# A change to a kernel

A Trainium2 kernel in Tile. Each change is traced through the code before it is run; then its result is given, and at the end why.

## The inputs

From the reference program:

~~~python
D_MODEL = 1024
BATCH = 1
SEQ = 512
DEPTH = 2
F32 = jnp.float32
N_MIXERS = 4
N_META = 16
EXPAND = 2
D_INNER = EXPAND * D_MODEL
RMS_EPS = 1e-6
LN_EPS = 1e-5
ROPE_THETA = 10000.0
Q_BLOCK = 128
HY_SHORT = 3
HY_EMB = 33
HY_BANDS = (HY_EMB - 1) // 2
HY_HIDDEN = 64
HY_SHORT_DECAY_PCT = 0.3
HY_LONG_DECAY_PCT = 1.5
HY_DECAY_TARGET = 1e-2
HY_FILTER_EPS = 1e-6
DA_HEAD_DIM = 64
DA_V_DIM = 2 * DA_HEAD_DIM
DA_HEADS = D_INNER // DA_V_DIM
DA_QK = DA_HEADS * 2 * DA_HEAD_DIM
DA_NORM_EPS = 1e-5
GDN_HEAD_DIM = 128
GDN_V_HEADS = D_INNER // GDN_HEAD_DIM
GDN_K_HEADS = GDN_V_HEADS // 2
GDN_QK = GDN_K_HEADS * GDN_HEAD_DIM
GDN_SHORT = 3
GDN_CHUNK = 64
CF_WIDTH = 31
N_A = (DEPTH + 3) // N_MIXERS
N_B = (DEPTH + 2) // N_MIXERS
N_C = (DEPTH + 1) // N_MIXERS
N_D = DEPTH // N_MIXERS
kernel_name = "hybrid_bidir_interleaved_encoder"
~~~

The reference program's inputs, by name, type and shape:

~~~text
x: float32 [1, 512, 1024]
meta: float32 [16, 1024]
norm_pre: float32 [2, 1024]
norm_post: float32 [2, 1024]
hy_w_in: float32 [1, 1024, 8192]
hy_b_in: float32 [1, 8192]
hy_conv_w: float32 [1, 3, 6144]
hy_conv_b: float32 [1, 6144]
hy_f_w1: float32 [1, 33, 64]
hy_f_b1: float32 [1, 64]
hy_f_w2: float32 [1, 64, 64]
hy_f_b2: float32 [1, 64]
hy_f_w3: float32 [1, 64, 64]
hy_f_b3: float32 [1, 64]
hy_f_w4: float32 [1, 64, 4096]
hy_f_freq: float32 [1, 64]
hy_skip: float32 [1, 2048]
hy_w_out: float32 [1, 2048, 1024]
da_w_in: float32 [1, 1024, 8192]
da_lambda: float32 [1, 4, 64]
da_subln: float32 [1, 128]
da_w_out: float32 [1, 2048, 1024]
gdn_w_in: float32 [0, 1024, 6208]
gdn_conv_w: float32 [0, 3, 4096]
gdn_a_log: float32 [0, 2, 16]
gdn_dt_bias: float32 [0, 2, 16]
gdn_o_norm: float32 [0, 128]
gdn_w_out: float32 [0, 2048, 1024]
cf_w_in: float32 [0, 1024, 6144]
cf_b_in: float32 [0, 6144]
cf_dw_w: float32 [0, 31, 2048]
cf_dw_b: float32 [0, 2048]
cf_ln_g: float32 [0, 2048]
cf_ln_b: float32 [0, 2048]
cf_w_out: float32 [0, 2048, 1024]
cf_b_out: float32 [0, 1024]
~~~

## The kernel

This version passes the check below. Parts that the changes do not touch are left out, as marked.

~~~python
import math
from contextlib import ExitStack
import numpy as np
import concourse.bass as bass
import concourse.tile as tile
from concourse import mybir
from concourse.masks import make_identity
F32 = mybir.dt.float32
F32R = mybir.dt.float32r
I32 = mybir.dt.int32
AF = mybir.ActivationFunctionType
ALU = mybir.AluOpType
AX = mybir.AxisListType
PSUM = bass.MemoryType.PSUM
DRAM = bass.MemoryType.DRAM
P = 128
T = 528
TH = 264
META = 16
S = 512
D = 1024
E = 2048
KT = 8
NCH = 8
HEADS = 16
KB = 106
KTS = (106, 106, 106, 106, 104)
LAM_INIT = 0.8 - 0.6 * math.exp(-0.3 * 1)
NFFT = 1024
def shape_constants():
# ... lines 31 to 34 left out
    st = np.arange(16, dtype=f) / f(15)
# ... lines 36 to 49 left out
    def rot(tt):
        x = (np.asarray(tt) + 0.5)[:, None] * om
        s = np.where(np.asarray(tt) % 2 == 0, 1.0, -1.0)[:, None]
        return np.cos(x) + np.sin(x), (np.cos(x) - np.sin(x)) * s
    ev, od = np.arange(0, 256, 2), np.arange(1, 256, 2)
    neg = np.r_[np.arange(-16, 0, 2), np.arange(-15, 0, 2)]
    r = [rot(ev), rot(od)]
    vbas = np.stack([[r[q][k] for q in (0, 1)] for k in (0, 1)]).transpose(2, 0, 1, 3)
    rn = np.concatenate(rot(neg), axis=1)
# ... lines 59 to 66 left out
    rope = np.stack([np.tile(np.cos(ang), (4, 1)), np.tile(np.concatenate([-np.sin(ang), np.sin(ang)]), (2, 1))],
                    axis=1)
    c = dict(feat=feat, decay=decay, dtail=dtail, hbas=hbas, vbas=vbas, nbas=nbas, ibas=ibas, rope=rope)
    return {k: np.ascontiguousarray(v, dtype=f) for k, v in c.items()}
def lay_out(inp):
    a = {k: np.asarray(v) for k, v in inp.items()}
# ... lines 73 to 78 left out
    def mtiles(w, order):
        w4 = w.reshape(KT, P, -1, P).transpose(2, 1, 0, 3)
        return w4[order]
    order = []
    for c in range(NCH):
# ... lines 84 to 102 left out
    heads = lambda w: w.reshape(KT, P, HEADS, P).transpose(2, 1, 0, 3)
    d["w_k"] = heads(wi[:, E:2 * E])
    d["w_q"] = heads(wi[:, :E])
    d["w_z"] = heads(wi[:, 3 * E:])
# ... lines 107 to 110 left out
    d["w_out1"] = a["da_w_out"][0].reshape(16, P, D)
    return {k: np.ascontiguousarray(v) for k, v in d.items()}
def view(t, off, *dims, parts=None):
    pd = list(t.ap[0])
    if parts is not None:
        pd = [pd[0], parts]
    return bass.AP(tensor=t.tensor, offset=t.offset + off, ap=[pd] + [list(x) for x in dims])
class Filler:
    def __init__(self, trunk, items):
        self.trunk, self.items, self.at, self.step = trunk, items, 0, 0
        self.tiles, self.credit = {}, 0.0
    def fetch(self, i):
        if i < len(self.items) and i not in self.tiles:
            self.tiles[i] = [self.trunk.wtile(src) for src in self.items[i][0]]
    def one(self):
        i = self.at
        srcs, steps = self.items[i]
        if self.step == 0:
            self.fetch(i)
        cost, body = steps[self.step]
        body(self.tiles[i])
        self.step += 1
        if self.step == 1:
# ... lines 134 to 138 left out
    def run(self, us, until=None):
        self.credit += us
        end = len(self.items) if until is None else until
        while self.credit > 0 and self.at < end:
            self.one()
    def upto(self, end):
        while self.at < end:
            self.one()
        self.credit = min(self.credit, 0.0)
class Trunk:
    def __init__(self, ctx, tc, I, out, dbg=None):
        self.ctx, self.tc, self.nc, self.I, self.out, self.dbg = ctx, tc, tc.nc, I, out, dbg
        self.n = 0
    def name(self, s):
        self.n += 1
        return f"{s}_{self.n}"
    def tl(self, pool, shape, dt, tag, **kw):
        return pool.tile(shape, dt, tag=tag, name=self.name(tag), **kw)
    def load(self, dst, src):
        self.nc.sync.dma_start(dst, src)
    def copy_parts(self, dst, src):
        self.nc.sync.dma_start(dst.bitcast(F32), src.bitcast(F32))
    def hi(self, dst, src):
        self.nc.scalar.copy(dst, src)
    def lo(self, dst, src, hi, eng=None):
        (eng or self.nc.vector).tensor_tensor(dst, src, hi.bitcast(F32), op=ALU.subtract)
    def rsqrt(self, dst, src, scale, eps, n, rows=P):
        v, p = self.nc.vector, self.small
        a = self.tl(p, [P, 8], F32, "rs_a")[:rows, :n]
        y = self.tl(p, [P, 8], F32, "rs_y")[:rows, :n]
        q = self.tl(p, [P, 8], F32, "rs_q")[:rows, :n]
        v.tensor_scalar(a, src, scale, eps, op0=ALU.mult, op1=ALU.add)
        v.tensor_scalar(y.bitcast(I32), a.bitcast(I32), 1, None, op0=ALU.logical_shift_right)
        v.tensor_scalar(y.bitcast(I32), y.bitcast(I32), -1, 0x5F3759DF, op0=ALU.mult, op1=ALU.add)
        v.tensor_scalar(a, a, -0.5, None, op0=ALU.mult)
        for i in range(3):
            v.tensor_tensor(q, y, y, op=ALU.mult)
            v.tensor_tensor(q, q, a, op=ALU.mult)
            v.scalar_tensor_tensor(dst if i == 2 else y, q, 1.5, y, op0=ALU.add, op1=ALU.mult)
    def square(self, pool, part, src, k):
        if k < 2:
            part[k] = self.tl(pool, [P, TH], F32, "sqa", bufs=4)
            self.nc.scalar.activation(part[k], src, AF.Square)
        else:
            sq = self.tl(pool, [P, T], F32, "E", bufs=3)[:, :TH]
            self.nc.scalar.activation(sq, src, AF.Square)
            (self.nc.gpsimd if k % 2 else self.nc.vector).tensor_tensor(part[k % 2], part[k % 2], sq, op=ALU.add)
    def ss_close(self, part):
        nc = self.nc
        ps = self.tl(self.psB, [P, 512], F32, "b")
        for j in range(0, TH, P):
            m = min(P, TH - j)
            for i in (0, 1):
                nc.tensor.matmul(ps[:m, j // P:j // P + 1], part[i][:, j:j + m], self.ones[:, 0:1],
                                 start=i == 0, stop=i == 1)
        ss = self.tl(self.small, [P, 8], F32, "ss")
        nc.vector.memset(ss, 1.0)
        nc.vector.tensor_copy(ss[:, 0:2], ps[:, 0:2])
        nc.vector.tensor_copy(ss[:TH - 2 * P, 2:3], ps[:TH - 2 * P, 2:3])
        r = self.tl(self.small, [P, 8], F32, "rms")
        self.rsqrt(r[:, 0:3], ss[:, 0:3], 1.0 / D, 1e-6, 3)
        rb = self.tl(self.psB, [P, 512], F32, "b")
        for j in range(0, TH, P):
            m = min(P, TH - j)
            dg = self.tl(self.small, [P, P], F32, "diag", bufs=4)
            nc.vector.tensor_scalar(dg[:m, :m], self.ident[:m, :m], r[:m, j // P:j // P + 1], None, op0=ALU.mult)
            nc.tensor.matmul(rb[:, j:j + m], self.ones[:m, :], dg[:m, :m], start=True, stop=True)
        return rb
    def run(self):
        ctx, tc, nc, I = self.ctx, self.tc, self.nc, self.I
        pool = lambda name, **kw: ctx.enter_context(tc.tile_pool(name=name, **kw))
        self.psA = pool("psA", bufs=2, space=PSUM)
        self.psB = pool("psB", bufs=4, space=PSUM)
        self.cst = pool("cst", bufs=1)
        self.small = pool("small", bufs=2)
        self.wp = pool("wp", bufs=3)
# ... lines 215 to 231 left out
    def wtile(self, src, eng=None):
        raw = self.tl(self.wp, [P, 1024], F32, "wr", bufs=2)
        self.load(raw, src)
        h = self.tl(self.wp, [P, 1024], F32R, "wh")
        l = self.tl(self.wp, [P, 1024], F32R, "wl")
        self.hi(h, raw)
        self.lo(l, raw, h, eng)
        return h, l
    def project(self, ps, wt, first, part):
        te = self.nc.tensor
        wh, wl = wt
        for k in range(4 * part, 4 * part + 4):
            wk = slice(k * P, (k + 1) * P)
            for q, (w, x) in enumerate(((wh, self.xh), (wh, self.xl), (wl, self.xh))):
                st, sp = (k == 0 and q == 0), (k == KT - 1 and q == 2)
                if first:
                    te.matmul(ps, w[:, wk], x[:, k, first:T], start=st, stop=sp)
                else:
                    for h in (0, 1):
                        te.matmul(ps[:, h, :TH], w[:, wk], x[:, k, h * TH:(h + 1) * TH], start=st, stop=sp)
    def project_half(self, out, wt, h):
        wh, wl = wt
        for k in range(KT):
            wk = slice(k * P, (k + 1) * P)
            for q, (w, x) in enumerate(((wh, self.xh), (wh, self.xl), (wl, self.xh))):
                self.nc.tensor.matmul(out, w[:, wk], x[:, k, h * TH:(h + 1) * TH],
                                      start=(k == 0 and q == 0), stop=(k == KT - 1 and q == 2))
    def hyena(self):
        tc, nc, I = self.tc, self.nc, self.I
        v, g, s, te = nc.vector, nc.gpsimd, nc.scalar, nc.tensor
        with ExitStack() as cx:
            pool = lambda name, **kw: cx.enter_context(tc.tile_pool(name=name, **kw))
# ... lines 264 to 291 left out
            with ExitStack() as fx:
                fpool = lambda name: fx.enter_context(tc.tile_pool(name=name, bufs=1))
# ... lines 294 to 297 left out
                with tc.tile_pool(name="pf", bufs=1) as pf:
# ... lines 299 to 323 left out
    def first_load(self, pf):
        rows = []
        for j in range(5):
            n = P if j < 4 else T - 4 * P
            t = self.tl(pf, [P, D], F32, "row", bufs=3)
            self.load(t[:n], self.I["h0"][j * P:j * P + n])
            rows.append(t[:n])
        xt = self.tl(pf, [P, KT, T], F32, "xt")
        for k in range(KT):
            self.load(xt[:, k], self.I["xT"][:, k])
        return rows, xt
    def first_norm(self, pf, pa, loaded):
        nc = self.nc
# ... lines 337 to 344 left out
        for h in (0, 1):
            rb = self.tl(self.psB, [P, 512], F32, "b")
            for j in range(5):
                n = P if j < 4 else T - 4 * P
                a, b = max(j * P, h * TH), min(j * P + n, (h + 1) * TH)
                if a < b:
# ... lines 351 to 355 left out
        for k in range(KT):
            xn = self.tl(pa, [P, T], F32, "cv", bufs=4)
            for h in (0, 1):
                sl = slice(h * TH, (h + 1) * TH)
                nc.vector.scalar_tensor_tensor(xn[:, sl], xt[:, k, sl], self.gains[:, 0, k:k + 1], rbs[h][:, :TH],
                                               op0=ALU.mult, op1=ALU.mult)
            self.hi(self.xh[:, k], xn)
            self.lo(self.xl[:, k], xn, self.xh[:, k])
    def in_items(self, pa, b_in, cw, cb2, c, kinds, res):
        return [([self.I["w_in0"][8 * c + idx]],
                 [(2.75, lambda w, idx=idx, part=part: self.in_tile(pa, b_in, cw, cb2, c, idx, w[0], res, part))
                  for part in (0, 1)]) for idx in kinds]
    def in_tile(self, pa, b_in, cw, cb2, c, idx, wt, res, part):
        nc = self.nc
        v, g, s, te = nc.vector, nc.gpsimd, nc.scalar, nc.tensor
        wh, wl = wt
        i, kind = (idx // 2, "vx"[idx % 2]) if idx < 4 else ((idx - 4) // 2, "yz"[idx % 2])
        mt = {"v": 32, "x": 16, "y": 0, "z": 48}[kind] + 2 * c + i
        if part == 0:
            res["ps"] = self.tl(self.psA, [P, 2, 512], F32, "a")
        ps = res["ps"]
        self.project(ps, wt, 0, part)
        if part == 0:
            return
        pv = ps[:, :, :TH]
        r2 = lambda t: t.rearrange("p (h t) -> p h t", h=2)
        if kind == "z":
# ... lines 383 to 386 left out
            res["G", i] = gt
            return
        u = self.tl(pa, [P, T + 2], F32, "u", bufs=2)
        g.memset(u[:, 0:1], 0.0)
        g.memset(u[:, T + 1:T + 2], 0.0)
        s.activation(r2(u[:, 1:T + 1]), pv, AF.Identity, bias=b_in[:, mt:mt + 1])
        y = self.tl(pa, [P, T], F32, "cv", bufs=4)
        s.activation(r2(y), pv, AF.Identity, bias=cb2[:, mt:mt + 1], scale=cw[:, 1, mt:mt + 1])
        v.scalar_tensor_tensor(y, u[:, 0:T], cw[:, 0, mt:mt + 1], y, op0=ALU.mult, op1=ALU.add)
        v.scalar_tensor_tensor(y, u[:, 2:T + 2], cw[:, 2, mt:mt + 1], y, op0=ALU.mult, op1=ALU.add)
# ... lines 397 to 402 left out
    def sine_layer(self, pool, ps, dst, fb, col, rows):
        v, s = self.nc.vector, self.nc.scalar
        shp = lambda t: t[:rows].rearrange("p (h t) -> p h t", h=2)
        a = self.tl(pool, [P, T], F32, "sa", bufs=1)
        k = self.tl(pool, [P, T], F32, "sk", bufs=1)
        v.tensor_scalar(shp(a), ps[:rows, :, :TH], fb[:rows, col:col + 1], fb[:rows, 0:1], op0=ALU.add, op1=ALU.mult)
        magic = 12582912.0
        v.tensor_scalar(k[:rows], a[:rows], 1.0 / (2 * math.pi), magic, op0=ALU.mult, op1=ALU.add)
# ... lines 411 to 418 left out
    def tables(self, pf, vb, nb, ib, hb):
        g, I = self.nc.gpsimd, self.I
        fl = lambda t: t.rearrange("p a b c -> p (a b c)")
        for a in (0, 1):
# ... lines 423 to 441 left out
    def net_load(self, pf):
        t = {}
        for n, shape in (("feat", [33, T]), ("f_w1", [33, 64]), ("f_w2", [64, 64]), ("f_w3", [64, P]), ("f_fb", [P, 4])):
            t[n] = self.tl(pf, shape, F32, n)
            self.load(t[n], self.I[n])
        return t
    def filter_net(self, pf, hs, t):
        cur = t["feat"]
        for li, (w, rows) in enumerate((("f_w1", 64), ("f_w2", 64), ("f_w3", P))):
            ps = self.tl(self.psA, [P, 2, 512], F32, "a")
            for h in (0, 1):
                self.nc.tensor.matmul(ps[:rows, h, :TH], t[w], cur[:, h * TH:(h + 1) * TH], start=True, stop=True)
            nxt = self.tl(pf, [rows, T], F32, "hd", bufs=2)
            self.sine_layer(pf, ps, nxt, t["f_fb"], li + 1, rows)
            cur = nxt
        self.hi(hs, cur)
        self.lo(hs[64:], cur[64:], hs[64:])
    def filters(self, ph, hs, hb, dtl, rnt, dpf, dpb, hsp, run):
        nc = self.nc
        v, g, s = nc.vector, nc.gpsimd, nc.scalar
        odd = self.tl(self.acc, [P, 2, 2, 4, 256], F32R, "acc")
        even = self.tl(ph, [P, 2, 2, 4, 256], F32R, "pm2")
# ... lines 464 to 496 left out
    def taps(self, ph, c, hs, part):
        nc, I = self.nc, self.I
        v, g, s, te = nc.vector, nc.gpsimd, nc.scalar, nc.tensor
        pmh, pml = part
        w4 = self.tl(ph, [P, 2, 256], F32, "w4")
# ... lines 502 to 512 left out
        for q in range(4):
            dec = self.tl(ph, [P, 256], F32, "dec", bufs=3)
            self.load(dec, I["decay"][c][:, q])
            ps = self.tl(self.psB, [P, 512], F32, "b")
            s0 = 256 * (q % 2) + q // 2
            lhs = hs[:, s0:s0 + 255:2]
# ... lines 519 to 525 left out
            if q == 0:
                v.tensor_tensor(ab, pa[:, 0], pa[:, 1], op=ALU.max)
                v.tensor_tensor(pm[0:1, 0], pm[0:1, 0], pm[0:1, 1], op=ALU.add)
                v.tensor_scalar(pm[0:1, 0], pm[0:1, 0], 0.5, None, op0=ALU.mult)
            else:
                v.tensor_tensor(pa[:, 0], pa[:, 0], pa[:, 1], op=ALU.max)
                g.tensor_tensor(ab, ab, pa[:, 0], op=ALU.add)
            self.hi(pmh[:, :, q], pm)
            self.lo(pml[:, :, q], pm, pmh[:, :, q], g if q % 2 else v)
        return w4h, w4l, ab
    def tap_sums(self, c, got, hs, dtl, tail, nrm):
        te = self.nc.tensor
        w4h, w4l, ab = got
        pst = self.tl(self.psB, [P, 512], F32, "b")
        for pm in (0, 1):
            for i in (0, 1):
# ... lines 542 to 549 left out
    def tap_transform(self, ph, jt, hb, part, dst):
        nc = self.nc
        v, s = nc.vector, nc.scalar
        ho = self.tl(ph, [P, 4, 256], F32, "ho", bufs=2)
        ps = self.tl(self.psA, [P, 2, 512], F32, "a")
        for a in (0, 1):
            for par in (0, 1):
# ... lines 557 to 568 left out
    def long_conv(self, pb, c, st, vb, nb, ib, rnt, dpf, dpb, hsp, skip, vn, run, need):
        nc, I = self.nc, self.I
        v, g, s, te = nc.vector, nc.gpsimd, nc.scalar, nc.tensor
        hf = []
        for jt in (0, 1):
            h = self.tl(pb, [P, 2, 2, 256], F32, "H", bufs=2)
            self.load(h.rearrange("p a b c -> p (a b) c"), hsp[:, jt])
            hf.append(h)
        pse = self.tl(self.psB, [P, 512], F32, "b")
        pso = self.tl(self.psB, [P, 512], F32, "b")
        psn = self.tl(self.psB, [P, 512], F32, "b")
        for i in (0, 1):
            v1 = st["v1", i]
# ... lines 582 to 592 left out
            for pm in (0, 1):
                o = slice(pm * 256 + i * P, pm * 256 + (i + 1) * P)
                te.transpose(pse[:, o], f[:, pm, 0:128], self.ident)
                te.transpose(pso[:, o], f[:, pm, 128:256], self.ident)
                te.transpose(psn[:16, o], f[:, pm, 256:272], self.ident)
        vh, vl = [], []
        for ps in (pse, pso):
# ... lines 600 to 610 left out
        for jt in (0, 1):
            xs = []
            for r in (0, 1):
                ps = self.tl(self.psB, [P, 512], F32, "b")
                n = 0
                for q in (0, 1):
# ... lines 617 to 636 left out
            for q, t in ((0, t1), (1, t4)):
                self.hi(h[:, q], t)
                self.lo(l[:, q], t, h[:, q])
            zh.append(h)
            zl.append(l)
        run(14.0)
        gs = []
        for i in (0, 1):
            ct = 2 * c + i
            pq = []
            for q in (0, 1):
                ps = self.tl(self.psB, [P, 512], F32, "b")
                n = 0
                for r in (0, 1):
                    for jt in (0, 1):
                        a = slice(i * P, (i + 1) * P)
                        for (zz, bb) in ((zh, ib[0]), (zh, ib[1]), (zl, ib[0])):
                            te.matmul(ps[:, :272], zz[jt][:, r, q, a], bb[:, r, jt], start=(n == 0), stop=(n == 11))
                            n += 1
                pq.append(ps)
            v1 = st["v1", i]
            psb = self.tl(pb, [P, 272], F32, "Ps", bufs=1)
            rn, mrn = rnt[:, 0, ct:ct + 1], rnt[:, 1, ct:ct + 1]
            s.activation(psb, pq[0][:, :272], AF.Copy, scale=rn)
            y = self.tl(pb, [P, T], F32, "y", bufs=2)
            v.scalar_tensor_tensor(y[:, 0:T:2], pq[1][:, 0:264], rn, psb[:, 0:264], op0=ALU.mult, op1=ALU.add)
            v.scalar_tensor_tensor(y[:, 511:0:-2], pq[1][:, 0:256], mrn, psb[:, 0:256], op0=ALU.mult, op1=ALU.add)
            v.scalar_tensor_tensor(y[:, 513:T:2], pq[1][:, 264:272], mrn, psb[:, 264:272], op0=ALU.mult, op1=ALU.add)
            for dp, o0, sg, vo, yo in ((dpf, 15, (1, -1), 16, 512), (dpb, 15, (-1, 1), 16 + 512, 0)):
                pr = self.tl(pb, [P, 16, 16], F32, "cr", bufs=1)
                g.tensor_tensor(pr, view(dp, ct * 31 + o0, [sg[0], 16], [sg[1], 16]),
                                view(v1, vo, [0, 16], [1, 16]), op=ALU.mult)
                rd = self.tl(pb, [P, 16], F32, "rd", bufs=2)
                v.tensor_reduce(rd, pr, axis=AX.X, op=ALU.add)
                v.tensor_tensor(y[:, yo:yo + 16], y[:, yo:yo + 16], rd, op=ALU.add)
            v.scalar_tensor_tensor(y, v1[:, 16:], skip[:, ct:ct + 1], y, op0=ALU.mult, op1=ALU.add)
            if i == 0:
                need()
            g.tensor_tensor(y, y, st["G", i], op=ALU.mult)
            gh = self.tl(pb, [P, T], F32R, "gh", bufs=2)
            gl = self.tl(pb, [P, T], F32R, "gl", bufs=2)
            self.hi(gh, y)
            self.lo(gl, y, gh)
            gs.append((gh, gl))
        st["g"] = gs
        run(1000.0)
    def out_items(self, c, st):
        step = lambda w, dt: self.out_tile(c, st, w, dt)
        last = c == NCH - 1
        if last:
            steps = [(0.7, lambda w, dt=dt, h=h: self.out_half(c, st, w, dt, h)) for h in (0, 1) for dt in range(KT)]
        else:
            steps = [(1.4, lambda w, dt=dt: step(w, dt)) for dt in range(KT)]
        return [([self.I["w_out0"][2 * c + i] for i in (0, 1)], steps)]
    def out_half(self, c, st, ws, dt, h):
        nc = self.nc
        gs = st["g"]
        ps = self.tl(self.psB, [P, 512], F32, "b")
        sl = slice(h * TH, (h + 1) * TH)
        for i in (0, 1):
            for q, (a, b) in enumerate(((0, 0), (0, 1), (1, 0))):
                nc.tensor.matmul(ps[:, :TH], ws[i][a][:, dt * P:(dt + 1) * P], gs[i][b][:, sl],
                                 start=(i == 0 and q == 0), stop=(i == 1 and q == 2))
        ya = self.yacc[:, dt, sl]
        nc.vector.tensor_tensor(ya, ya, ps[:, :TH], op=ALU.add)
    def out_tile(self, c, st, ws, dt):
        nc = self.nc
        gs = st["g"]
        ps = self.tl(self.psA, [P, 2, 512], F32, "a")
        for i in (0, 1):
            for q, (a, b) in enumerate(((0, 0), (0, 1), (1, 0))):
                for h in (0, 1):
                    nc.tensor.matmul(ps[:, h, :TH], ws[i][a][:, dt * P:(dt + 1) * P],
                                     gs[i][b][:, h * TH:(h + 1) * TH],
                                     start=(i == 0 and q == 0), stop=(i == 1 and q == 2))
        ya = self.yacc[:, dt].rearrange("p (h t) -> p h t", h=2)
        if c == 0:
            nc.scalar.copy(ya, ps[:, :, :TH])
        else:
            nc.vector.tensor_tensor(ya, ya, ps[:, :, :TH], op=ALU.add)
    def boundary(self, pc, steps):
        nc, I = self.nc, self.I
        v, g, s = nc.vector, nc.gpsimd, nc.scalar
        sls = [slice(h * TH, (h + 1) * TH) for h in (0, 1)]
        xts = []
        for k in range(KT):
            xt = self.tl(pc, [P, T], F32, "pp", bufs=8)
            self.load(xt, I["xT"][:, k])
            xts.append(xt)
        rb = [None, None]
        for h, sl in enumerate(sls):
            part = [None, None]
            for k in range(KT):
                self.square(pc, part, self.yacc[:, k, sl], k)
            rb[h] = self.ss_close(part)
        for h, sl in enumerate(sls):
            part = [None, None]
            for k in range(KT):
                ya = self.yacc[:, k, sl]
                v.scalar_tensor_tensor(ya, ya, self.gains[:, 1, k:k + 1], rb[h][:, :TH], op0=ALU.mult, op1=ALU.mult)
                (v if k % 2 else g).tensor_tensor(ya, ya, xts[k][:, sl], op=ALU.add)
                self.square(pc, part, ya, k)
            rb[h] = self.ss_close(part)
        for h, sl in enumerate(sls):
            for k in range(KT):
                xn = self.tl(pc, [P, T], F32, "ev", bufs=2)[:, :TH]
                v.scalar_tensor_tensor(xn, self.yacc[:, k, sl], self.gains[:, 2, k:k + 1], rb[h][:, :TH],
                                       op0=ALU.mult, op1=ALU.mult)
                self.hi(self.xh[:, k, sl], xn)
                self.lo(self.xl[:, k, sl], xn, self.xh[:, k, sl])
            for step in steps:
                step(h)
    def turn_back(self, pc, tt, hh):
        pt = self.tl(self.psB, [P, 512], F32, "b")
        for k in range(4):
            self.nc.tensor.transpose(pt[:, k * P:(k + 1) * P],
                                     self.yacc[:, 4 * hh + k, META + tt * P:META + (tt + 1) * P], self.ident)
        ho = self.tl(pc, [P, S], F32, "th", bufs=1)
        self.nc.scalar.copy(ho, pt)
        self.load(self.h1d[tt, :, hh * 512:(hh + 1) * 512], ho)
    def attention(self):
        tc, nc, I = self.tc, self.nc, self.I
        v, g, s, te = nc.vector, nc.gpsimd, nc.scalar, nc.tensor
        r2 = lambda t: t.rearrange("p (h t) -> p h t", h=2)
        with ExitStack() as cx:
            pool = lambda name, **kw: cx.enter_context(tc.tile_pool(name=name, **kw))
            k1 = pool("k1", bufs=1)
            pc = pool("pc", bufs=2)
            rope = self.tl(k1, [P, 2, T], F32, "rope")
            self.load(rope, I["rope"])
            gp = self.tl(k1, [P, D], F32, "gp")
            self.load(gp, view(I["gpost"], 0, [1, D]).with_ap([[0, P], [1, D]]) if False else
                      bass.AP(tensor=I["gpost"].tensor, offset=0, ap=[[0, P], [1, D]]))
            sub = self.tl(k1, [P, 1], F32, "sub")
            self.load(sub, I["subln"])
            v.tensor_scalar(sub, sub, 0.5 * (1.0 - LAM_INIT), None, op0=ALU.mult)
            lv = self.tl(k1, [1, 4, 64], F32, "lv")
            self.load(lv, I["lam"])
            lp = self.tl(k1, [1, 2, 64], F32, "lp")
            v.tensor_tensor(lp, lv[:, 0::2], lv[:, 1::2], op=ALU.mult)
            l2 = self.tl(k1, [1, 4], F32, "l2")
            v.tensor_reduce(l2[:, 0:2], lp, axis=AX.X, op=ALU.add)
            s.activation(l2[:, 0:2], l2[:, 0:2], AF.Exp)
            v.tensor_tensor(l2[:, 2:3], l2[:, 1:2], l2[:, 0:1], op=ALU.subtract)
            v.tensor_scalar(l2[:, 2:3], l2[:, 2:3], LAM_INIT, None, op0=ALU.subtract)
            ps = self.tl(self.psB, [P, 512], F32, "b")
            te.matmul(ps[:, 0:1], self.ones[0:1, :], l2[:, 2:3], start=True, stop=True)
            nlam = self.tl(k1, [P, 1], F32, "nlam")
            v.tensor_copy(nlam, ps[:, 0:1])
            pairs = [{} for _ in range(HEADS // 2)]
            hs = [{"pair": pairs[h // 2], "h": h} for h in range(HEADS)]
            items, first = [], {}
            kq = lambda h: self.k_items(pc, hs[h], rope) + self.q_items(pc, hs[h], rope)
            for h in range(HEADS + 1):
                first[h] = len(items)
                if h + 1 < HEADS:
                    items += kq(h + 1)
                if 0 < h < HEADS:
                    items += self.z_items(pc, hs[h])
                if h % 2 == 0 and h < HEADS:
                    items += self.v_items(pc, h // 2, pairs[h // 2])
                if h == 0:
                    items.append(([], [(0.5, lambda w, tt=tt, hh=hh: self.turn_back(pc, tt, hh))
                                       for tt in range(4) for hh in (0, 1)]))
                if h % 2 == 1 and 3 <= h < HEADS - 1:
                    items += self.o_items((h - 3) // 2, pairs[(h - 3) // 2])
                if h == HEADS:
                    items += self.o_items(6, pairs[6])
            first[HEADS + 1] = len(items)
            items += self.o_items(7, pairs[7], lambda tt: self.finish(tt, gp, h1s[tt]))
            fill = Filler(self, items)
            self.boundary(pc, self.first_head(pc, hs[0], rope))
            for h in range(HEADS + 1):
                if h == 1:
                    self.yo = self.tl(self.acc, [P, 4, D], F32, "acc")
                fill.upto(first[h])
                self.attend(pc, hs[h] if h < HEADS else None, hs[h - 1] if h else None,
                            hs[h - 2] if h > 1 else None, sub, nlam, lambda us, h=h: fill.run(us, first[h + 1]))
            self.gate_out(pc, hs[HEADS - 1])
            h1s = []
            for tt in range(4):
                h1 = self.tl(pc, [P, D], F32, ("ks", "qs")[tt % 2], bufs=2)
                self.load(h1, self.h1d[tt])
                h1s.append(h1)
            fill.upto(len(items))
    def finish(self, tt, gp, h1):
        v, g, s = self.nc.vector, self.nc.gpsimd, self.nc.scalar
        y = self.yo[:, tt]
        sq = self.tl(self.wp, [P, D], F32, "wr", bufs=2)
        ss = self.tl(self.small, [P, 8], F32, "ss1")
        s.activation(sq, y, AF.Square, accum_out=ss[:, 0:1])
        r = self.tl(self.small, [P, 8], F32, "rms")
        self.rsqrt(r[:, 0:1], ss[:, 0:1], 1.0 / D, 1e-6, 1)
        for hh in (0, 1):
            sl = slice(hh * 512, (hh + 1) * 512)
            v.scalar_tensor_tensor(y[:, sl], y[:, sl], r[:, 0:1], gp[:, sl], op0=ALU.mult, op1=ALU.mult)
            (g if hh == 0 else v).tensor_tensor(y[:, sl], y[:, sl], h1[:, sl], op=ALU.add)
            self.load(self.out[tt * P:(tt + 1) * P, sl], y[:, sl])
    def first_head(self, pc, st, rope):
        wk, wq, wz = [self.wtile(self.I[n][0]) for n in ("w_k", "w_q", "w_z")]
        pk, pq = [self.tl(self.psA, [P, 2, 512], F32, "a") for _ in (0, 1)]
        def keys(h):
            self.project_half(pk[:, h, :TH], wk, h)
            if h == 1:
                self.k_split(pc, st, self.rotate(pc, pk[:, :, :TH], rope, 0, T, 1.0))
        def queries(h):
            self.project_half(pq[:, h, :TH], wq, h)
            if h == 1:
                self.q_split(pc, st, self.rotate(pc, pq[:, :, :TH], rope, 0, T, 0.125)[:, META:])
        def gates(h):
            ps = self.tl(self.psB, [P, 512], F32, "b")
            self.project_half(ps[:, :TH], wz, h)
            if h == 0:
                st["z"] = self.tl(pc, [P, S], F32, "zg", bufs=2)
            a, b = (META, TH) if h == 0 else (0, TH)
            o = h * (TH - META)
            self.z_gate(pc, ps[:, a:b], st["z"][:, o:o + b - a])
        return [keys, queries, gates]
    def k_items(self, pc, st, rope):
        def body(w, part):
            v, s = self.nc.vector, self.nc.scalar
            if part == 0:
                st["pk"] = self.tl(self.psA, [P, 2, 512], F32, "a")
            ps = st["pk"]
            self.project(ps, w[0], 0, part)
            if part == 0:
                return
            self.k_split(pc, st, self.rotate(pc, ps[:, :, :TH], rope, 0, T, 1.0))
        return [([self.I["w_k"][st["h"]]], [(2.7, lambda w, part=part: body(w, part)) for part in (0, 1)])]
    def k_split(self, pc, st, o):
        v = self.nc.vector
        ks = st["ks"] = self.tl(pc, [P, 2, T], F32R, "ks", bufs=2)
        a, b = slice(0, 64), slice(64, P)
        self.hi(ks[a, 0], o[a])
        self.hi(ks[b, 1], o[b])
        v.tensor_tensor(ks[b, 0], o[a], ks[a, 0].bitcast(F32), op=ALU.subtract)
        v.tensor_tensor(ks[a, 1], o[b], ks[b, 1].bitcast(F32), op=ALU.subtract)
    def q_items(self, pc, st, rope):
        def body(w, part):
            if part == 0:
                st["pq"] = self.tl(self.psB, [P, 512], F32, "b")
            ps = st["pq"]
            self.project(ps, w[0], META, part)
            if part == 0:
                return
            self.q_split(pc, st, self.rotate(pc, ps, rope, META, S, 0.125))
        return [([self.I["w_q"][st["h"]]], [(2.6, lambda w, part=part: body(w, part)) for part in (0, 1)])]
    def q_split(self, pc, st, o):
        qs = st["qs"] = self.tl(pc, [P, 2, S], F32R, "qs", bufs=2)
        ql = st["ql"] = self.tl(pc, [P, S], F32R, "ql", bufs=2)
        a, b = slice(0, 64), slice(64, P)
        self.hi(qs[a, 0], o[a])
        self.hi(qs[b, 1], o[b])
        self.lo(ql[a], o[a], qs[a, 0])
        self.lo(ql[b], o[b], qs[b, 1])
        self.hi(qs[b, 0], o[a])
        self.hi(qs[a, 1], o[b])
    def rotate(self, pc, ps, rope, n0, n, scale):
        v, g, s = self.nc.vector, self.nc.gpsimd, self.nc.scalar
        shp = (lambda t: t.rearrange("p (h t) -> p h t", h=2)) if n == T else (lambda t: t)
        x = self.tl(pc, [P, T], F32, "ev", bufs=2)[:, :n]
        y = self.tl(pc, [P, T], F32, "ev2", bufs=2)[:, :n]
        s.activation(shp(x), ps, AF.Copy, scale=scale)
        for blk in range(4):
            o, i = slice(32 * blk, 32 * blk + 32), slice(32 * (blk ^ 1), 32 * (blk ^ 1) + 32)
            s.activation(shp(y[o]), ps[i], AF.Copy, scale=scale)
        v.tensor_tensor(x, x, rope[:, 0, n0:], op=ALU.mult)
        v.tensor_tensor(y, y, rope[:, 1, n0:], op=ALU.mult)
        g.tensor_tensor(x, x, y, op=ALU.add)
        return x
    def v_items(self, pc, u, st):
        def body(wv, j):
            te = self.nc.tensor
            if j == 0:
                st["vh"] = self.tl(pc, [KB, 5, 256], F32R, "vh", bufs=2)
                st["vl"] = self.tl(pc, [KB, 5, 256], F32R, "vl", bufs=2)
            n = KTS[j]
            ps = self.tl(self.psB, [P, 512], F32, "b")
            for k in range(KT):
                wk = slice((k % 4) * 256, (k % 4) * 256 + 256)
                for q, (x, w) in enumerate(((self.xh, 0), (self.xh, 1), (self.xl, 0))):
                    te.matmul(ps[:n, :256], x[:, k, j * KB:j * KB + n], wv[k // 4][w][:, wk],
                              start=(k == 0 and q == 0), stop=(k == KT - 1 and q == 2))
            self.hi(st["vh"][:n, j], ps[:n, :256])
            self.lo(st["vl"][:n, j], ps[:n, :256], st["vh"][:n, j])
        return [([self.I["w_v"][u, i] for i in (0, 1)],
                 [(2.6, lambda w, j=j: body(w, j)) for j in range(5)])]
    def z_items(self, pc, st):
        def body(w, part):
            if part == 0:
                st["pz"] = self.tl(self.psB, [P, 512], F32, "b")
            ps = st["pz"]
            self.project(ps, w[0], META, part)
            if part == 0:
                return
            st["z"] = self.tl(pc, [P, S], F32, "zg", bufs=2)
            self.z_gate(pc, ps, st["z"])
        return [([self.I["w_z"][st["h"]]], [(2.6, lambda w, part=part: body(w, part)) for part in (0, 1)])]
    def z_gate(self, pc, ps, z):
        th = self.tl(pc, [P, S], F32, "th", bufs=1)[:, :z.shape[-1]]
        self.nc.scalar.activation(th, ps, AF.Tanh, scale=0.5)
        self.nc.vector.scalar_tensor_tensor(z, th, 1.0, ps, op0=ALU.add, op1=ALU.mult)
    def o_items(self, u, st, then=None):
        def body(ws, tt):
            gs = st["g"]
            for h in (0, 1):
                sl = slice(h * 512, (h + 1) * 512)
                ps = self.tl(self.psB, [P, 512], F32, "b")
                for i in (0, 1):
                    for q, (a, b) in enumerate(((0, 0), (0, 1), (1, 0))):
                        self.nc.tensor.matmul(ps, gs[i][a][:, tt * P:(tt + 1) * P], ws[i][b][:, sl],
                                              start=(i == 0 and q == 0), stop=(i == 1 and q == 2))
                if u == 0:
                    self.nc.scalar.copy(self.yo[:, tt, sl], ps)
                else:
                    self.nc.vector.tensor_tensor(self.yo[:, tt, sl], self.yo[:, tt, sl], ps, op=ALU.add)
            if then:
                then(tt)
        return [([self.I["w_out1"][2 * u + i] for i in (0, 1)],
                 [(2.7, lambda w, tt=tt: body(w, tt)) for tt in range(4)])]
    def attend(self, pc, new, old, older, sub, nlam, run):
        if new:
            new["s0"] = self.tl(self.small, [P, 4], F32, "s0")
            new["pr"] = []
        if old:
            self.turn(pc, old, 0)
        for i in range(4):
            if new:
                self.scores(pc, new, i, nlam)
            run(2.7)
            if older and i == 0:
                self.gate_out(pc, older)
            if old:
                self.turn(pc, old, i + 1)
                self.weigh(pc, old, i)
            run(2.7)
        if old:
            self.weigh(pc, old, 4)
            self.gate_in(pc, old, sub)
            run(2.7)
            self.gate_norm(pc, old)
        run(1000.0)
    def scores(self, pc, st, qt, nlam):
        v, s, te = self.nc.vector, self.nc.scalar, self.nc.tensor
        r2 = lambda t: t.rearrange("p (h t) -> p h t", h=2)
        s0, pr = st["s0"], st["pr"]
        ks, qs, ql = st["ks"], st["qs"], st["ql"]
        es = []
        sm = self.tl(self.small, [P, 4], F32, "sm")
        for mp in (0, 1):
            ps = self.tl(self.psA, [P, 2, 512], F32, "a")
            own = slice(64 * mp, 64 * mp + 64)
            tq = slice(qt * P, (qt + 1) * P)
            for h in (0, 1):
                te.matmul(ps[:, h, :TH], qs[:, mp, tq], ks[:, mp, h * TH:(h + 1) * TH], start=True, stop=False)
            for h in (0, 1):
                te.matmul(ps[:, h, :TH], ql[own, tq], ks[own, mp, h * TH:(h + 1) * TH], start=False, stop=True)
            mx = self.tl(self.small, [P, 1], F32, "mx")
            v.tensor_reduce(mx, ps[:, :, :TH], axis=AX.XY, op=ALU.max, negate=True)
            e = self.tl(pc, [P, T], F32, "E", bufs=3)
            s.activation(r2(e), ps[:, :, :TH], AF.Exp, bias=mx,
                         accum_out=s0[:, qt:qt + 1] if mp == 0 else sm[:, 0:1])
            es.append(e)
        v.reciprocal(sm[:, 1:2], sm[:, 0:1])
        v.scalar_tensor_tensor(sm[:, 2:3], s0[:, qt:qt + 1], nlam, sm[:, 1:2], op0=ALU.mult, op1=ALU.mult)
        p = self.tl(pc, [P, T], F32, "pp", bufs=8)
        v.scalar_tensor_tensor(p, es[1], sm[:, 2:3], es[0], op0=ALU.mult, op1=ALU.add)
        pr.append(p)
    def turn(self, pc, st, j):
        n = KTS[j]
        pt = self.tl(self.psB, [P, 512], F32, "b")
        for qt in range(4):
            self.nc.tensor.transpose(pt[:n, qt * P:(qt + 1) * P], st["pr"][qt][:, j * KB:j * KB + n], self.ident)
        h = self.tl(pc, [KB, S], F32R, "ph", bufs=2)
        l = self.tl(pc, [KB, S], F32R, "pl", bufs=2)
        self.hi(h[:n], pt[:n])
        self.lo(l[:n], pt[:n], h[:n])
        st["w", j] = h, l
    def weigh(self, pc, st, j):
        te = self.nc.tensor
        cs = slice((st["h"] % 2) * P, (st["h"] % 2) * P + P)
        vh, vl = st["pair"]["vh"], st["pair"]["vl"]
        if j == 0:
            st["po"] = self.tl(self.psB, [P, 512], F32, "b")
        po = st["po"]
        n = KTS[j]
        h, l = st["w", j]
        te.matmul(po, vh[:n, j, cs], h[:n], start=(j == 0), stop=False)
        te.matmul(po, vh[:n, j, cs], l[:n], start=False, stop=False)
        te.matmul(po, vl[:n, j, cs], h[:n], start=False, stop=(j == 4))
    def gate_in(self, pc, st, sub):
        s = self.nc.scalar
        sq = st["sq"] = self.tl(pc, [P, S], F32, "th", bufs=1)
        s.activation(sq, st["po"], AF.Square)
        ot = st["ot"] = self.tl(pc, [P, S], F32, "ot", bufs=2)
        s.activation(ot, st["po"], AF.Copy, scale=sub)
        i0 = st["i0"] = self.tl(self.small, [P, 4], F32, "i0")
        self.nc.vector.reciprocal(i0, st["s0"])
    def gate_norm(self, pc, st):
        v, te = self.nc.vector, self.nc.tensor
        pss = self.tl(self.psB, [P, 512], F32, "b")
        for qt in range(4):
            te.matmul(pss[:, qt:qt + 1], st["sq"][:, qt * P:(qt + 1) * P], self.ones[:, 0:1], start=True, stop=True)
# ... lines 1040 to 1051 left out
    def gate_out(self, pc, st):
        v, g, te = self.nc.vector, self.nc.gpsimd, self.nc.tensor
        pb = self.tl(self.psB, [P, 512], F32, "b")
        for qt in range(4):
            te.matmul(pb[:, qt * P:(qt + 1) * P], self.ones, st["dg"][qt], start=True, stop=True)
        ot = st["ot"]
        v.tensor_tensor(ot, ot, pb, op=ALU.mult)
        g.tensor_tensor(ot, ot, st["z"], op=ALU.mult)
        gh = self.tl(pc, [P, S], F32R, "gh", bufs=3)
        gl = self.tl(pc, [P, S], F32R, "gl", bufs=3)
        self.hi(gh, ot)
        self.lo(gl, ot, gh)
        st["pair"].setdefault("g", []).append((gh, gl))
def kernel(**inputs):
    import concourse.bacc as _bacc
    from concourse.bass_utils import run_bass_kernel_spmd as _run
    arrays = lay_out(inputs)
    nc = _bacc.Bacc("TRN2", target_bir_lowering=False, num_devices=1)
    I = {k: nc.dram_tensor("in_" + k, v.shape, mybir.dt.from_np(v.dtype), kind="ExternalInput").ap()
         for k, v in arrays.items()}
    out = nc.dram_tensor("out_0", (S, D), F32, kind="ExternalOutput").ap()
    with tile.TileContext(nc) as tc, ExitStack() as ctx:
        Trunk(ctx, tc, I, out).run()
    r = _run(nc, [{"in_" + k: v for k, v in arrays.items()}], core_ids=[0])
    return r.results[0]["out_0"].reshape(1, S, D)
~~~

## The check

Each version is built for the chip and then run in the instruction-level simulator with its race detector on. The run must end, and the outputs must be finite and agree with the reference within bounds. A version can fail by a data race, a semaphore race, a deadlock, NaN or inf, wrong values, a read of memory that it has not written, or a refusal by the build. The simulator fills memory that was never written with NaN and refuses most reads of bytes that still belong to an earlier tile. Tile gives a tile its slot at its first write; tiles of one tag take their slots in the order in which the code first writes them, while other ready work may be reordered; a deadlock over slots is found when the kernel is built. The race detector takes semaphore waits and drains, with what follows from them, as order. Queue order serves between TensorE's matmuls and transposes, except in the row-tile case below; on another engine it does not order a compute instruction's write after an earlier compute instruction's read, whatever the distance. It also counts as data races, when nothing orders them, two engines on one PSUM bank and 32-partition quadrant, reads included; two matmuls from different row tiles of one tiling mode into one bank and quadrant; and two Pool instructions in which different Q7 cores both read or both write the same 16 partitions, the cores being counted from each operand's start partition. A wait on an engine's compute instruction covers its earlier compute instructions. Most reads of SBUF or PSUM bytes last written under another tensor's name are refused, padding included.

## Change 1, to the kernel above

~~~diff
--- before.py
+++ after.py
@@ -739,7 +739,7 @@
             rb[h] = self.ss_close(part)
         for h, sl in enumerate(sls):
             for k in range(KT):
-                xn = self.tl(pc, [P, T], F32, "ev", bufs=2)[:, :TH]
+                xn = self.tl(pc, [P, S], F32, "ot", bufs=2)[:, :TH]
                 v.scalar_tensor_tensor(xn, self.yacc[:, k, sl], self.gains[:, 2, k:k + 1], rb[h][:, :TH],
                                        op0=ALU.mult, op1=ALU.mult)
                 self.hi(self.xh[:, k, sl], xn)
@@ -834,15 +834,19 @@
             self.load(self.out[tt * P:(tt + 1) * P, sl], y[:, sl])
     def first_head(self, pc, st, rope):
         wk, wq, wz = [self.wtile(self.I[n][0]) for n in ("w_k", "w_q", "w_z")]
-        pk, pq = [self.tl(self.psA, [P, 2, 512], F32, "a") for _ in (0, 1)]
+        xk, xq = self.rotate_tiles(pc), self.rotate_tiles(pc)
+        def part(w, xy, h, scale):
+            ps = self.tl(self.psA, [P, 2, 512], F32, "a")[:, 0]
+            self.project_half(ps[:, :TH], w, h)
+            self.rotate_in(xy, ps[:, :TH], slice(h * TH, (h + 1) * TH), scale)
         def keys(h):
-            self.project_half(pk[:, h, :TH], wk, h)
+            part(wk, xk, h, 1.0)
             if h == 1:
-                self.k_split(pc, st, self.rotate(pc, pk[:, :, :TH], rope, 0, T, 1.0))
+                self.k_split(pc, st, self.rotate(xk, rope, 0, T))
         def queries(h):
-            self.project_half(pq[:, h, :TH], wq, h)
+            part(wq, xq, h, 0.125)
             if h == 1:
-                self.q_split(pc, st, self.rotate(pc, pq[:, :, :TH], rope, 0, T, 0.125)[:, META:])
+                self.q_split(pc, st, self.rotate(xq, rope, 0, T)[:, META:])
         def gates(h):
             ps = self.tl(self.psB, [P, 512], F32, "b")
             self.project_half(ps[:, :TH], wz, h)
@@ -853,16 +857,15 @@
             self.z_gate(pc, ps[:, a:b], st["z"][:, o:o + b - a])
         return [keys, queries, gates]
     def k_items(self, pc, st, rope):
-        def body(w, part):
-            v, s = self.nc.vector, self.nc.scalar
-            if part == 0:
-                st["pk"] = self.tl(self.psA, [P, 2, 512], F32, "a")
-            ps = st["pk"]
-            self.project(ps, w[0], 0, part)
-            if part == 0:
-                return
-            self.k_split(pc, st, self.rotate(pc, ps[:, :, :TH], rope, 0, T, 1.0))
-        return [([self.I["w_k"][st["h"]]], [(2.7, lambda w, part=part: body(w, part)) for part in (0, 1)])]
+        def body(w, h):
+            ps = self.tl(self.psB, [P, 512], F32, "b")
+            self.project_half(ps[:, :TH], w[0], h)
+            if h == 0:
+                st["xk"] = self.rotate_tiles(pc)
+            self.rotate_in(st["xk"], ps[:, :TH], slice(h * TH, (h + 1) * TH), 1.0)
+            if h == 1:
+                self.k_split(pc, st, self.rotate(st["xk"], rope, 0, T))
+        return [([self.I["w_k"][st["h"]]], [(2.7, lambda w, h=h: body(w, h)) for h in (0, 1)])]
     def k_split(self, pc, st, o):
         v = self.nc.vector
         ks = st["ks"] = self.tl(pc, [P, 2, T], F32R, "ks", bufs=2)
@@ -879,7 +882,9 @@
             self.project(ps, w[0], META, part)
             if part == 0:
                 return
-            self.q_split(pc, st, self.rotate(pc, ps, rope, META, S, 0.125))
+            xy = self.rotate_tiles(pc)
+            self.rotate_in(xy, ps, slice(0, S), 0.125)
+            self.q_split(pc, st, self.rotate(xy, rope, META, S))
         return [([self.I["w_q"][st["h"]]], [(2.6, lambda w, part=part: body(w, part)) for part in (0, 1)])]
     def q_split(self, pc, st, o):
         qs = st["qs"] = self.tl(pc, [P, 2, S], F32R, "qs", bufs=2)
@@ -891,17 +896,20 @@
         self.lo(ql[b], o[b], qs[b, 1])
         self.hi(qs[b, 0], o[a])
         self.hi(qs[a, 1], o[b])
-    def rotate(self, pc, ps, rope, n0, n, scale):
-        v, g, s = self.nc.vector, self.nc.gpsimd, self.nc.scalar
-        shp = (lambda t: t.rearrange("p (h t) -> p h t", h=2)) if n == T else (lambda t: t)
-        x = self.tl(pc, [P, T], F32, "ev", bufs=2)[:, :n]
-        y = self.tl(pc, [P, T], F32, "ev2", bufs=2)[:, :n]
-        s.activation(shp(x), ps, AF.Copy, scale=scale)
+    def rotate_tiles(self, pc):
+        return [self.tl(pc, [P, T], F32, n, bufs=2) for n in ("ev", "ev2")]
+    def rotate_in(self, xy, ps, sl, scale):
+        s = self.nc.scalar
+        x, y = xy
+        s.activation(x[:, sl], ps, AF.Copy, scale=scale)
         for blk in range(4):
             o, i = slice(32 * blk, 32 * blk + 32), slice(32 * (blk ^ 1), 32 * (blk ^ 1) + 32)
-            s.activation(shp(y[o]), ps[i], AF.Copy, scale=scale)
-        v.tensor_tensor(x, x, rope[:, 0, n0:], op=ALU.mult)
-        v.tensor_tensor(y, y, rope[:, 1, n0:], op=ALU.mult)
+            s.activation(y[o, sl], ps[i], AF.Copy, scale=scale)
+    def rotate(self, xy, rope, n0, n):
+        v, g = self.nc.vector, self.nc.gpsimd
+        x, y = [t[:, :n] for t in xy]
+        v.tensor_tensor(x, x, rope[:, 0, n0:n0 + n], op=ALU.mult)
+        v.tensor_tensor(y, y, rope[:, 1, n0:n0 + n], op=ALU.mult)
         g.tensor_tensor(x, x, y, op=ALU.add)
         return x
     def v_items(self, pc, u, st):
~~~

### Trace

1. The diff, hunk by hunk.
 - boundary: `xn` moves from tag "ev" ([P, T]) to tag "ot" ([P, S], bufs=2), still cut to `[:, :TH]`.
 - first_head: the two long-lived psA tiles `pk`, `pq` go. Two tile pairs `xk`, `xq` (tags "ev", "ev2") come. A helper `part` takes one psA tile per half and drains it at once.
 - k_items: one psA tile held over two steps becomes one psB tile per half. `project` becomes `project_half`, and `st["xk"]` lives across the two steps.
 - q_items: rotate split into tiles, copy in, and arithmetic.
 - rotate: split into `rotate_tiles`, `rotate_in` and `rotate`.

2. boundary and "ot". The old tag was [P, 528]; the new one is [P, 512], of which 264 columns are used, so the cut is in bounds. The other printed writer is `gate_in`: `self.tl(pc, [P, S], F32, "ot", bufs=2)`, with the same shape and bufs, so the tag does not grow. Each `xn` is written by VectorE, read by ScalarE in `self.hi` and by VectorE in `self.lo`, and then is dead. Sixteen of them go through two slots in code order. The first `gate_in` comes in attend(1), after all of them. Each needs only its predecessor's readers, which come earlier in the code.

3. Why "ev" cannot clash in boundary. Does anything between keys(0) and queries(1) want a third "ev"? For h=0 the steps write xk.x, xk.y, then xq.x, xq.y: both slots of both tags are full until h=1. In between run gates(0), with tags "th" and "zg", then eight `xn` for h=1, now on "ot". Then keys(1) completes `xk` and queries(1) completes `xq`. With the old tag, `xn` would have wanted an "ev" slot held by xk, whose release needs `self.xh[:, k, sl]` from that `xn`; the tag change removes that cycle. `square` and `ss_close` ran before and use "sqa", "E" and psB. Slot order matches: `xk` and `xq` are both created early, but first written in the order keys, queries.

4. PSUM in first_head. `part` takes `self.tl(self.psA, [P, 2, 512], F32, "a")[:, 0]`, a [128, 512] view in the tile's first bank. `project_half(ps[:, :TH], w, h)` writes 264 fp32, 1056 bytes, inside 2 KiB. It issues 24 matmuls; start is set at k=0, q=0 and stop at k=7, q=2, a single group in that bank. Four tiles in all pass through two slots, and each is drained by five ScalarE activations. Only ScalarE reads it after TensorE, a dependence Tile tracks, so no two engines are left unordered on the bank. psB at this moment holds rb[0] and rb[1], plus one for gates: three of four.

5. Does keys(0) read only what exists? `x[:, k, h * TH:(h + 1) * TH]` for h=0 covers columns 0 to 263 of `xh` and `xl`, written by the eight `hi`/`lo` pairs just before. For h=1 it covers 264 to 527, written in the second trip. Both halves therefore see finished data before the matmuls.

6. `rotate_in` operands. With sl = 0:264 the Copy writes `x[:, 0:264]` from a [128, 264] view. For blk=0, `y[0:32, 0:264]` comes from `ps[32:64]`; blk=1 is the reverse; blk=2 writes 64:96 from 96:128; blk=3 writes 96:128 from 64:96. All 128 partitions of y get this half, and the second trip with sl = 264:528 fills the rest. The operands are ScalarE reads of fp32 PSUM and fp32 writes to SBUF, starting at multiples of 32 partitions, with matching [32, 264] shapes. The Trainium skill's PSUM page allows ScalarE such reads.

7. `rotate(xk, rope, 0, T)`: `t[:, :528]`, and rope slices 0:528. Every byte read was written in step 6. Scale 1.0 was applied on the way in, 0.125 for queries, as the old call had them. The rotated query result is cut by `[:, META:]`, giving 512 columns for `q_split`'s [P, 2, 512] and [P, 512] tiles. The sum `x, x, y` on GpSimd is all SBUF, each core on its own partitions; its VectorE predecessors are tracked by Tile.

8. q_items. `ps` is a [P, 512] psB tile, `slice(0, S)` fills x and y columns 0 to 511, and rotate takes `[:, :512]` with rope 16:528. The 16 unwritten tail columns of the [P, 528] tiles are never read. The values are unchanged.

9. k_items by hand. Step h=0: psB tile, 24 matmuls into columns 0:264, tiles made, first half copied. Step h=1: a new psB tile, second half, rotate, `k_split`. `w[0]` is the `(h, l)` pair of `wtile`, which `project_half` unpacks as `wh, wl`. The three product terms and their order over k agree with `project`. The lambda binds `h=h`, and inside `body` `h` is the half, while the head index stays in `st["h"]` and is evaluated for the weight source. No capture goes astray.

10. Could psB now deadlock? Long holders in attend are `po` (five weighs) and one of `pq` or `pz`. In code order the filler finishes an item before starting the next, so there k's tile never coexists with an unfinished pq or pz. Transients are `turn`'s pt, `gate_out`'s pb, `gate_norm`'s pss, o_items' ps, and now k's ps. At a k step the holders are `po` and k's own tile, leaving two for transients. With pq or pz held the count is what it was. gate_norm is partly left out; the diff does not alter it.

11. Does k's drain wait on something later? It needs an "ev" and "ev2" slot. At most the preceding head's q pair and this k pair are live, two of two. The q pair dies in `q_split`, which needs a "qs" slot. In attend(1) the fill makes head 2's qs, and head 0's was last used by scores in attend(0). "ks" goes the same way: heads h and h+1 occupy two slots and head h-1's scores are past. In the tail, h1 tiles in "ks"/"qs" come after the last scores. Between k's two steps, `xk` holds one slot, and no non-filler printed code takes "ev" or "ev2".

12. psA after the change: `scores` takes two tiles per query tile, each drained by the max and Exp; with k gone from psA, nothing is held there over a filler call in `attention`. That relaxes the pool. The VectorE max and ScalarE Exp on one bank are unchanged and Tile orders same-bank pairs.

13. Forecast. No fault emerges from the printed lines. The riskiest new access is the half-filled `xk`/`xq` pair kept over boundary's second trip; it is closed by `xn = self.tl(pc, [P, S], F32, "ot", bufs=2)[:, :TH]`, which leaves "ev" to the two pairs. The next risk is psB pressure, closed by the per-half drain in `body`. The version should end with the same values as before and pass.

Verdict before the run: it passes the check (chance of passing: 90 in 100).

### Result

The version passed the check.

## Why change 1 passed

A near version deadlocked:

~~~text
DeadlockException: Deadlock detected!
Tile wr_1356_8844 (needed by I-8845, InstDMACopy from kernel.py::158) is waiting for a slot of tag 'wr' of pool 'wp' (bufs=2); all of that tag's slots are held by wr_1336_8726, wr_1342_8764.
Tile wh_1337_8728 (needed by I-8730, InstTensorCopy from kernel.py::162) is waiting for a slot of tag 'wh' of pool 'wp' (bufs=3); all of that tag's slots are held by wh_1207_8134, wh_1210_8140, wh_1213_8146.
Tile ev_1312_8563 (needed by I-8564, InstTensorScalarPtr from kernel.py::743) is waiting for a slot of tag 'ev' of pool 'pc' (bufs=2); all of that tag's slots are held by ev_1215_8150, ev_1217_8152.
[cut]
~~~

From that version to this one:

~~~diff
--- before.py
+++ after.py
@@ -740,5 +740,5 @@
         for h, sl in enumerate(sls):
             for k in range(KT):
-                xn = self.tl(pc, [P, T], F32, "ev", bufs=2)[:, :TH]
+                xn = self.tl(pc, [P, S], F32, "ot", bufs=2)[:, :TH]
                 v.scalar_tensor_tensor(xn, self.yacc[:, k, sl], self.gains[:, 2, k:k + 1], rb[h][:, :TH],
                                        op0=ALU.mult, op1=ALU.mult)
~~~

The place most easily broken is `boundary`. `keys(0)` and `queries(0)` now fill half of `xk` and `xq` in the first trip of `for h, sl in enumerate(sls):`. Each pair holds one "ev" and one "ev2" slot until `rotate` and the split run at `h == 1`, so both slots of both tags stay taken over the second trip. That trip first makes eight `xn`, which feed `self.hi(self.xh[:, k, sl], xn)` and the matching `lo`; `keys(1)` needs those columns.

The line that keeps it right is `xn = self.tl(pc, [P, S], F32, "ot", bufs=2)[:, :TH]`. It takes `xn` out of "ev". The other printed user of "ot", `gate_in`, first writes in `attend(1)`, after `boundary`.

The near version differs only there. Its message has ev_1312, needed by I-8564, waiting while ev_1215 and ev_1217 hold the tag: by the hunk header, kernel.py::743 is the `v.scalar_tensor_tensor(xn, ...)` line, and the tile numbers fit the first `xn` of the second trip against `xk` and `xq`. The names wh_1207, wh_1210 and wh_1213 likely are the first head's three weights, held for the same unfinished second halves; the waits of wh_1337 and wr_1356 then follow. The rule, a tile waiting on a slot whose release depends on it, comes from the check and the message.

The trace in hindsight. The forecast was right. Step 3 decided it: it named the cycle that the old tag would have made, and the near version's message bears it out. Step 10's list of psB transients is incomplete: it leaves out `v_items`' `ps` and `turn_back`'s `pt`, which also take tag "b" and are each drained within their own step. Recounted: 24 matmuls and five activations per half, sixteen `xn` in two slots, 264 columns of 512, 16 unread tail columns.

Step 10 rested on `one`, partly left out, for an item ending before the next begins, and on `gate_norm`, also partly left out. The pass settles for this build and simulated run the open doubts about psB pressure and the slots of "ev", "ks" and "qs"; a run on the chip is not run.

To carry over. When a change makes tiles live across a loop trip, list what that trip first writes under the same tag, and check whether the holders' release depends on one of those writes.
